# A change to a kernel

A Trainium2 kernel in Tile for eight cores. Each change is traced through the code before it is run; then its result is given, and at the end why.

## The inputs

From the reference program:

~~~python
D_MODEL = 1024
BATCH = 1
SEQ = 256
DEPTH = 1
MOBA_HEADS = 8
MOBA_HEAD_DIM = 64
MOBA_WIDTH = MOBA_HEADS * MOBA_HEAD_DIM
MOBA_BLOCK = 256
MOBA_TOPK = 3
MOBA_Q_CHUNK = 16
ROPE_THETA = 10000.0
GLA_HEADS = 4
GLA_DK = D_MODEL // 4
GLA_DV = D_MODEL // 2
GLA_HEAD_K = GLA_DK // GLA_HEADS
GLA_HEAD_V = GLA_DV // GLA_HEADS
GLA_GATE_RANK = 16
GLA_GATE_NORM = 16.0
GLA_CHUNK = 64
N_BRANCH = 2
RMS_EPS = 1e-6
NEG_INF = -1e30
IN_SPLITS = (
    MOBA_WIDTH, MOBA_WIDTH, MOBA_WIDTH, MOBA_WIDTH,
    GLA_DK, GLA_DK, GLA_DV, GLA_DV,
    GLA_GATE_RANK,
    D_MODEL, D_MODEL,
)
N_IN = sum(IN_SPLITS)
kernel_name = "hybrid_moba_gla_gated_merge"
_drawn_inputs = setup_float32
def setup_float32(seed: int = 0) -> dict:
    key = jax.random.key(0)
    ks = jax.random.split(key, 11)
    nrm = jax.random.normal
    return {
        "x": nrm(ks[0], (BATCH, SEQ, D_MODEL), jnp.float32),
        "norm_in_g": 1.0 + 0.01 * nrm(ks[1], (DEPTH, D_MODEL), jnp.float32),
        "w_in": nrm(ks[2], (DEPTH, D_MODEL, N_IN), jnp.float32) * D_MODEL ** -0.5,
        "b_merge": 0.01 * nrm(ks[3], (DEPTH, N_BRANCH, D_MODEL), jnp.float32),
        "w_gla_fg2": nrm(ks[4], (DEPTH, GLA_GATE_RANK, GLA_DK), jnp.float32) * GLA_GATE_RANK ** -0.5,
        "b_gla_fg": 0.1 * nrm(ks[5], (DEPTH, GLA_DK), jnp.float32),
        "gla_norm_g": 1.0 + 0.01 * nrm(ks[6], (DEPTH, GLA_HEAD_V), jnp.float32),
        "w_proj_a": nrm(ks[7], (DEPTH, MOBA_WIDTH, D_MODEL), jnp.float32) * MOBA_WIDTH ** -0.5,
        "w_proj_b": nrm(ks[8], (DEPTH, GLA_DV, D_MODEL), jnp.float32) * GLA_DV ** -0.5,
        "w_out": nrm(ks[9], (DEPTH, D_MODEL, D_MODEL), jnp.float32) * D_MODEL ** -0.5,
        "norm_f_g": 1.0 + 0.01 * nrm(ks[10], (D_MODEL,), jnp.float32),
    }
def setup_float32(seed=0):
    import zlib
    import numpy as np
    out = dict(_drawn_inputs(seed))
    spreads = {}
    factors = {'norm_in_g': 8.0,
     'b_merge': 43.487,
     'b_gla_fg': 4.095,
     'gla_norm_g': 60.027,
     'norm_f_g': 34.052}
    for name, (base, spread) in spreads.items():
        noise = np.random.default_rng([zlib.crc32(name.encode()), seed]).standard_normal(out[name].shape)
        drawn = base * np.exp(spread * noise) if base else spread * noise
        out[name] = __import__('jax').numpy.asarray(drawn.astype(out[name].dtype))
    for name, factor in factors.items():
        out[name] = (out[name] * factor).astype(out[name].dtype)
    return out
def setup_inputs():
    return {k: jnp.asarray(v).astype(jnp.bfloat16) for k, v in setup_float32(0).items()}
~~~

## The kernel

This version passes the check below.

~~~python
import ml_dtypes
import numpy as np
import concourse.bass as bass
from concourse import mybir
F32 = mybir.dt.float32
BF = mybir.dt.bfloat16
U16 = mybir.dt.uint16
ACT = mybir.ActivationFunctionType
ALU = mybir.AluOpType
AX = mybir.AxisListType
GROUPS = [list(range(8))]
COLS8 = ("core_a", "core_b", "hbm")
HEAD4 = ("core_a", "core_b")
EMAX = 2.0**115
def input_shard_spec():
    return {
        "w_proj_a": (None, None, COLS8),
        "w_proj_b": (None, None, COLS8),
        "w_out": (None, None, COLS8),
        "b_merge": (None, None, COLS8),
        "w_gla_fg2": (None, None, HEAD4),
        "b_gla_fg": (None, HEAD4),
        "gla_norm_g": (None, "hbm"),
        "norm_f_g": (COLS8,),
    }
def _rope_tables():
    half = 32
    inv = 1.0 / (10000.0 ** (np.arange(half, dtype=np.float64) / half))
    ang = np.arange(256, dtype=np.float64)[None, :] * inv[:, None]
    cos, sin = np.cos(ang), np.sin(ang)
    c = np.concatenate([cos, cos], 0)
    s = np.concatenate([sin, -sin], 0)
    tab = np.stack([np.concatenate([c * 0.125, c], 0), np.concatenate([s * 0.125, s], 0)], 1)
    return tab.astype(ml_dtypes.bfloat16)
def kernel(tc, ins, outs):
    nc = tc.nc
    x, out = ins["x"][0], outs[0][0]
    rope = nc.inline_tensor(_rope_tables(), name="rope_tab")
    W = ins["w_in"][0].rearrange("(p k) n -> p k n", k=8)
    V, A, G, PE, SP = nc.vector, nc.scalar, nc.gpsimd, nc.tensor, nc.sync
    mm = PE.matmul
    with (
        tc.sbuf_pool(name="sb", bufs=1) as sb,
        tc.psum_pool(name="ps", bufs=8) as pp,
        tc.manual_schedule(),
    ):
        def ps(shape, dt=F32):
            return pp.tile(shape, dt, tag="ps", name="pst")
        def T(shape, dt, name):
            return sb.tile(shape, dt, name=name)
        OAB = T([128, 8, 256], BF, "OAB")
        M = T([128, 8, 256], BF, "M")
        F = T([128, 8, 256], BF, "F")
        SQ = T([128, 8, 2], F32, "SQ")
        xt = [T([128, 1024], BF, f"xt{i}") for i in range(2)]
        g_in = T([128, 8], BF, "g_in")
        w_gf = T([128, 8, 32], BF, "w_gf")
        w_gqk = T([128, 8, 128], BF, "w_gqk")
        w_mqk = T([128, 8, 128], BF, "w_mqk")
        w_gv = T([128, 8, 128], BF, "w_gv")
        w_mv = T([128, 8, 64], BF, "w_mv")
        w_gate = T([128, 8, 128], BF, "w_gate")
        w_ga = T([128, 8, 128], BF, "w_ga")
        w_gb = T([128, 8, 128], BF, "w_gb")
        rt = T([128, 2, 256], BF, "rt")
        cst = T([128, 2, 384], BF, "cst")
        wpab = T([128, 8, 128], BF, "wpab")
        wo = T([128, 8, 128], BF, "wo")
        xres = T([128, 2, 128], BF, "xres")
        wfg = T([128, 64], BF, "wfg")
        bfg = T([128, 64], BF, "bfg")
        gng = T([128, 1], BF, "gng")
        bm = T([128, 2], BF, "bm")
        gf = T([128, 128], BF, "gf")
        V.memset(wfg[:], 0.0)
        V.memset(w_gf[:, :, 16:32], 0.0)
        SP.dma_start(out=xt[0][:], in_=x[0:128, :])
        A.dma_start(out=g_in[:], in_=ins["norm_in_g"][0].rearrange("(p k) -> p k", k=8))
        A.dma_start(out=xt[1][:], in_=x[128:256, :])
        A.dma_start(out=bfg[:], in_=ins["b_gla_fg"][0].partition_broadcast(128))
        A.preload_act_table_set("natural_log_exp_and_others")
        pid = SP.partition_id()
        par = pid % 2
        head = pid // 2
        SP.dma_start(out=w_gf[:, :, 0:16], in_=W[:, :, 3584:3600])
        def wload(tile, specs):
            at = 0
            for off, n in specs:
                SP.dma_start(out=tile[:, :, at : at + n], in_=W[:, :, bass.ds(off, n)])
                at += n
        wload(w_gqk, [(head * 64 + 2048, 64), (head * 64 + 2304, 64)])
        wload(w_mqk, [(pid * 64, 64), (pid * 64 + 512, 64)])
        SP.dma_start(out=rt[:], in_=rope[:, :, :])
        wload(w_gate, [(pid * 64 + 1536, 64), (pid * 64 + 3072, 64)])
        wload(w_gv, [(pid * 64 + 2560, 64), (head * 128 + 64 - par * 64 + 2560, 64)])
        wload(w_mv, [(pid * 64 + 1024, 64)])
        SP.dma_start(out=gng[64:128, :], in_=ins["gla_norm_g"][0].rearrange("(p o) -> p o", o=1))
        SP.dma_start(out=bm[:], in_=ins["b_merge"][0].rearrange("b p -> p b"))
        wload(w_gb, [(pid * 128 + 4624, 128)])
        wload(w_ga, [(pid * 128 + 3600, 128)])
        SP.dma_start(out=gf[:], in_=ins["norm_f_g"][:].partition_broadcast(128))
        SP.dma_start(out=wpab[0:64], in_=ins["w_proj_a"][0].rearrange("(k p) n -> p k n", p=64))
        SP.dma_start(out=wpab[64:128], in_=ins["w_proj_b"][0].rearrange("(k p) n -> p k n", p=64))
        SP.dma_start(out=xres[:], in_=x.rearrange("(a p) d -> p a d", p=128)[:, :, bass.ds(pid * 128, 128)])
        ones = T([128, 128], BF, "ones")
        ident = T([128, 128], BF, "ident")
        onesf = T([128, 128], F32, "onesf")
        perm = T([128, 128], BF, "perm")
        tri = T([128, 128], BF, "tri")
        zero = T([128, 512], BF, "zero")
        V.memset(zero[:], 0.0)
        G.memset(ones[:], 1.0)
        G.affine_select(out=ident[:], in_=ones[:], pattern=[[-1, 128]], compare_op=ALU.is_equal, fill=0.0, base=0, channel_multiplier=1)
        for g in range(4):
            G.dma_start(out=wfg[32 * g : 32 * g + 16, :], in_=ins["w_gla_fg2"][0])
        V.memset(onesf[:], 1.0)
        epsb = T([128, 1], F32, "epsb")
        V.memset(epsb[:], 1e-6)
        eps64 = T([128, 1], F32, "eps64")
        V.memset(eps64[:], 64e-6)
        qb_ = T([64, 256], BF, "qb_")
        kb_ = T([64, 256], BF, "kb_")
        V.memset(qb_[:], 0.0)
        V.memset(kb_[:], 0.0)
        Ab = T([128, 3, 128], BF, "Ab")
        V.memset(Ab[:], 0.0)
        vm = T([128, 2, 64], BF, "vm")
        def warm(n, w=512):
            t = ps([128, w])
            for _ in range(n):
                mm(t[:], zero[:, 0:128], zero[:, 0:w], start=True, stop=True, skip_group_check=True)
        warm(5)
        pv = perm[:].rearrange("p (b h i) -> p b h i", b=2, h=2)
        iv = ident[:].rearrange("p (b h i) -> p b h i", b=2, h=2)
        G.tensor_copy(pv[:, :, 0, :], iv[:, :, 1, :])
        G.tensor_copy(pv[:, :, 1, :], iv[:, :, 0, :])
        G.affine_select(out=tri[:], in_=zero[:, 0:128], pattern=[[-1, 128]], compare_op=ALU.is_ge, fill=-1e30, base=0, channel_multiplier=1)
        with tc.collective(replica_groups=GROUPS, shared_outs=[OAB[:], M[:], F[:], SQ[:]], sems=5) as cc:
            s1, s2, s3, s4, s5 = cc.sems
            sel = G.affine_select
            cq, ck = cst[:, 0], cst[:, 1]
            mid = T([128, 128], BF, "mid")
            upto = cq[:, 256:384]
            past = ck[:, 256:384]
            def blk(ap, side, w):
                return ap.rearrange("p (n h w) -> p n h w", h=2, w=w)[:, :, side, :]
            def tri3(ap, w):
                return ap.rearrange("p (n w) -> p n w", w=w)
            sel(out=upto, in_=ones[:], pattern=[[1, 128]], compare_op=ALU.is_ge, fill=0.0, base=0, channel_multiplier=-1)
            sel(out=tri3(mid[:], 32), in_=tri3(ones[:], 32), pattern=[[32, 4], [0, 32]], compare_op=ALU.is_ge, fill=0.0, base=15, channel_multiplier=-1)
            G.tensor_tensor(cq[:, 0:128], upto, mid[:], ALU.subtract)
            G.tensor_tensor(ck[:, 0:128], mid[:], upto, ALU.subtract)
            sel(out=past, in_=ones[:], pattern=[[-1, 128]], compare_op=ALU.is_ge, fill=0.0, base=-1, channel_multiplier=1)
            for w, at in ((64, 128), (32, 192)):
                n = 64 // w
                sel(out=tri3(cq[:, at : at + 64], w), in_=blk(upto, 1, w), pattern=[[-2 * w, n], [0, w]], compare_op=ALU.is_ge, fill=0.0, base=-w, channel_multiplier=1)
                sel(out=tri3(ck[:, at : at + 64], w), in_=blk(past, 0, w), pattern=[[2 * w, n], [0, w]], compare_op=ALU.is_ge, fill=0.0, base=w - 1, channel_multiplier=-1)
            hT = T([128, 8, 256], BF, "hT")
            G8 = T([128, 8, 128], BF, "G8")
            ssq = T([128, 2], F32, "ssq")
            rstd = T([128, 2], F32, "rstd")
            lnx = T([128, 2], F32, "lnx")
            junk = T([128, 1024], BF, "junk")
            R = T([128, 256], F32, "R")
            dg = T([128, 2, 128], F32, "dg")
            rb = ps([128, 256])
            gfp = ps([128, 256])
            V.tensor_copy(G8[:], g_in[:].unsqueeze(2).to_broadcast([128, 8, 128]))
            for i in range(2):
                xv = xt[i][:].rearrange("t (p k) -> t k p", k=8)
                for h in range(2):
                    tp = ps([128, 4, 128], BF)
                    ks = slice(4 * h, 4 * h + 4)
                    for k in range(4):
                        PE.transpose(tp[:, k, :], xv[:, 4 * h + k, :], ident[:])
                    V.tensor_tensor(hT[:, ks, 128 * i : 128 * i + 128], tp[:], G8[:, ks], ALU.mult)
            A.activation(junk[:], xt[0][:], ACT.Square, accum_out=ssq[:, 0:1])
            A.activation(junk[:], xt[1][:], ACT.Square, accum_out=ssq[:, 1:2])
            A.activation(lnx[:], ssq[:], ACT.Ln, bias=epsb[:], scale=1.0 / 1024)
            A.activation(rstd[:], lnx[:], ACT.Exp, scale=-0.5)
            for i in range(2):
                A.mul(dg[:, i, :], ident[:], rstd[:, i : i + 1])
            gfT = T([128, 256], BF, "gfT")
            for i in range(2):
                tk = slice(128 * i, 128 * i + 128)
                for k in range(2):
                    for g in range(4):
                        mm(gfp[32 * g : 32 * g + 32, tk], w_gf[:, 2 * g + k, :], hT[:, 2 * g + k, tk], start=(k == 0), stop=(k == 1), tile_position=(0, 32 * g), skip_group_check=True)
            V.tensor_copy(gfT[:], gfp[:])
            def projT(w, n, between=None, at=4):
                t = ps([n, 256])
                for k in range(8):
                    if between and k == at:
                        between()
                    mm(t[:], w[:, k, :], hT[:, k, :], start=(k == 0), stop=(k == 7))
                return t
            def projN(w, n, evac):
                for i in range(2):
                    t = ps([128, n])
                    for k in range(8):
                        mm(t[:], hT[:, k, 128 * i : 128 * i + 128], w[:, k, :], start=(k == 0), stop=(k == 7))
                    evac(i, t)
            gngf = T([128, 1], F32, "gngf")
            nbm = T([128, 2], F32, "nbm")
            zp = [ps([128, 64]) for _ in range(2)]
            def zmm():
                for i in range(2):
                    mm(zp[i][:], gfT[:, 128 * i : 128 * i + 128], wfg[:], start=True, stop=True)
                for i in range(2):
                    mm(rb[:, 128 * i : 128 * i + 128], onesf[:], dg[:, i, :], start=True, stop=True)
            gqkp = projT(w_gqk, 128, zmm)
            z = T([128, 2, 64], F32, "z")
            za = T([128, 2, 64], F32, "za")
            L = T([128, 2, 64], BF, "L")
            for i in range(2):
                V.scalar_tensor_tensor(z[:, i], zp[i][:], rstd[:, i : i + 1], bfg[:], ALU.mult, ALU.add)
            A.activation(za[:], z[:], ACT.Abs)
            V.tensor_copy(R[:], rb[:])
            V.tensor_scalar(z[:], z[:], 0.0, None, ALU.min)
            A.activation(za[:], za[:], ACT.Exp, scale=-1.0)
            A.activation(za[:], za[:], ACT.Ln, bias=1.0)
            gqk = T([128, 256], BF, "gqk")
            V.tensor_tensor(L[:], z[:], za[:], ALU.subtract)
            V.tensor_tensor(gqk[:], gqkp[:], R[:], ALU.mult)
            mqkp = projT(w_mqk, 128)
            mqk = T([128, 256], BF, "mqk")
            A.copy(mqk[:], mqkp[:])
            RT = T([128, 2, 256], BF, "RT")
            t12 = T([128, 2, 256], BF, "t12")
            G.tensor_tensor(RT[:], rt[:], R[:].unsqueeze(1).to_broadcast([128, 2, 256]), ALU.mult)
            G.tensor_copy(gngf[64:128, :], gng[64:128, :])
            G.tensor_scalar(nbm[:], bm[:], -1.0, None, ALU.mult)
            El = T([128, 256], BF, "El")
            Ev = T([128, 384], BF, "Ev")
            Dl = ps([128, 256])
            Dv = ps([128, 384])
            sides = [slice(0, 64), slice(64, 128)]
            for i in range(2):
                for a, pr in enumerate(sides):
                    mm(Dl[pr, 128 * i : 128 * i + 128], L[:, i], cst[:, a, 0:128], start=True, stop=True)
            A.activation(El[:], Dl[:], ACT.Exp, scale=1.0 / 16)
            for i in range(2):
                for a, pr in enumerate(sides):
                    o = Dv[pr, 0:256].rearrange("p (l t w) -> p t l w", l=2, t=2)[:, i]
                    mm(o, L[:, i], cst[:, a, 128:256], start=True, stop=True)
            for a, pr in enumerate(sides):
                mm(Dv[pr, 256:384], L[:, 1 - a], cst[:, a, 256:384], start=True, stop=True)
            A.activation(Ev[:], Dv[:], ACT.Exp, scale=1.0 / 16)
            V.tensor_tensor(t12[:], mqk[:].unsqueeze(1).to_broadcast([128, 2, 256]), RT[:], ALU.mult)
            qkp = [ps([64, 256]) for _ in range(2)]
            qkr = [T([64, 256], BF, f"qkr{s}") for s in range(2)]
            def rotary():
                for a, pr in enumerate(sides):
                    mm(qkp[a][:], ident[:, pr], t12[:, 0, :], start=True, stop=False)
                    mm(qkp[a][:], perm[:, pr], t12[:, 1, :], start=False, stop=True)
            gtp = projT(w_gate, 128, rotary)
            zg = T([128, 256], F32, "zg")
            eg = T([128, 256], F32, "eg")
            Gt = T([128, 256], F32, "Gt")
            for a in range(2):
                A.copy(qkr[a][:], qkp[a][:])
            qr, kr = qkr
            ql = T([64, 256], BF, "ql")
            kl = T([64, 256], BF, "kl")
            qa_ = T([64, 128], BF, "qa_")
            ka_ = T([64, 128], BF, "ka_")
            qc_ = T([64, 128], BF, "qc_")
            kc_ = T([64, 128], BF, "kc_")
            def v4(ap, w, side):
                return ap.rearrange("p (n h w) -> p n h w", h=2, w=w)[:, :, side, :]
            def v3(ap, w):
                return ap.rearrange("p (n w) -> p n w", w=w)
            V.tensor_scalar(El[:], El[:], EMAX, 1.0 / EMAX, ALU.min, ALU.max)
            V.tensor_tensor(ql[:], El[0:64, :], gqk[0:64, :], ALU.mult)
            V.tensor_tensor(kl[:], El[64:128, :], gqk[64:128, :], ALU.mult)
            V.tensor_tensor(v4(qb_[:], 64, 1), v3(Ev[0:64, 0:128], 64), v4(gqk[0:64, :], 64, 1), ALU.mult)
            V.tensor_tensor(v4(kb_[:], 64, 0), v3(Ev[64:128, 0:128], 64), v4(gqk[64:128, :], 64, 0), ALU.mult)
            V.tensor_tensor(v3(qc_[:], 32), v3(Ev[0:64, 128:256], 32), v4(gqk[0:64, :], 32, 1), ALU.mult)
            V.tensor_tensor(v3(kc_[:], 32), v3(Ev[64:128, 128:256], 32), v4(gqk[64:128, :], 32, 0), ALU.mult)
            V.tensor_tensor(qa_[:], Ev[0:64, 256:384], gqk[0:64, 128:256], ALU.mult)
            V.tensor_tensor(ka_[:], Ev[64:128, 256:384], gqk[64:128, 0:128], ALU.mult)
            V.tensor_tensor(zg[:], gtp[:], R[:], ALU.mult)
            A.activation(eg[:], zg[:], ACT.Exp, scale=-1.0)
            Sp = ps([128, 384])
            mm(Sp[:, 0:128], ident[:], tri[:], start=True, stop=False, skip_group_check=True)
            mm(Sp[:, 256:384], ident[:], tri[:], start=False, stop=False, skip_group_check=True)
            mm(Sp[:, 0:128], qr[:, 0:128], kr[:, 0:128], start=False, stop=False, skip_group_check=True)
            mm(Sp[:, 128:256], qr[:, 128:256], kr[:, 0:128], start=False, stop=False, skip_group_check=True)
            mm(Sp[:, 256:384], qr[:, 128:256], kr[:, 128:256], start=False, stop=True, skip_group_check=True)
            Ap = ps([128, 3, 128])
            mm(Ap[:, 0, :], kb_[:, 0:128], qb_[:, 0:128], start=True, stop=False, skip_group_check=True)
            mm(Ap[:, 2, :], kb_[:, 128:256], qb_[:, 128:256], start=False, stop=False, skip_group_check=True)
            mm(Ap[:, 1, :], ka_[:], qa_[:], start=False, stop=False, skip_group_check=True)
            for t in range(2):
                for j in range(2):
                    c = 32 * (2 * t + j)
                    mm(Ap[64 * j : 64 * j + 32, 2 * t, 64 * j + 32 : 64 * j + 64], kc_[:, c : c + 32], qc_[:, c : c + 32], start=False, stop=False, skip_group_check=True)
                for j in range(4):
                    c = 32 * (4 * t + j)
                    mm(Ap[32 * j : 32 * j + 32, 2 * t, 32 * j : 32 * j + 32], kl[:, c : c + 32], ql[:, c : c + 32], start=False, stop=(t == 1 and j == 3), skip_group_check=True)
            nmx = T([128, 2], F32, "nmx")
            lsum = T([128, 2], F32, "lsum")
            rl = T([128, 2], F32, "rl")
            Pb = T([128, 384], BF, "Pb")
            parts = ((0, 128), (128, 384))
            def pexp(i):
                a0, a1 = parts[i]
                A.activation(Pb[:, a0:a1], Sp[:, a0:a1], ACT.Exp, bias=nmx[:, i : i + 1], accum_out=lsum[:, i : i + 1])
            for i, (a0, a1) in enumerate(parts):
                V.tensor_reduce(nmx[:, i : i + 1], Sp[:, a0:a1], AX.X, ALU.max, negate=True)
            V.tensor_scalar(eg[:], eg[:], 2.0**60, None, ALU.min)
            A.copy(Ab[:, 1, :], Ap[:, 1, :])
            for t in (0, 2):
                V.copy_predicated(Ab[:, t, :], upto.bitcast(U16), Ap[:, t, :])
            pexp(0)
            pexp(1)
            vg = T([128, 2, 128], BF, "vg")
            def gvout(i, t):
                if i == 0:
                    V.tensor_scalar(vg[:, i, :], t[:], rstd[:, i : i + 1], None, ALU.mult)
                else:
                    A.activation(eg[:], eg[:], ACT.Ln, bias=1.0)
                    A.mul(vg[:, i, :], t[:], rstd[:, i : i + 1])
            projN(w_gv, 128, gvout)
            A.activation(eg[:], eg[:], ACT.Exp, scale=-1.0)
            for i, (a0, a1) in enumerate(parts):
                V.reciprocal(rl[:, i : i + 1], lsum[:, i : i + 1])
                V.tensor_scalar(Pb[:, a0:a1], Pb[:, a0:a1], rl[:, i : i + 1], None, ALU.mult)
            V.tensor_tensor(Gt[:], zg[:], eg[:], ALU.mult)
            zz = T([128, 2, 256], F32, "zz")
            def sig1(j):
                V.tensor_tensor(zz[:, j], gp[j][:], R[:], ALU.mult)
                A.activation(zz[:, j], zz[:, j], ACT.Exp, scale=-1.0, bias=nbm[:, j : j + 1])
            def sig2(j):
                V.tensor_scalar(zz[:, j], zz[:, j], 2.0**60, None, ALU.min)
                A.activation(zz[:, j], zz[:, j], ACT.Ln, bias=1.0)
                A.activation(zz[:, j], zz[:, j], ACT.Exp, scale=-1.0)
            obp = ps([128, 256])
            mm(obp[:], vg[:, 0, :], Ab[:, 0:2, :], start=True, stop=False, skip_group_check=True)
            mm(obp[:, 128:256], vg[:, 1, :], Ab[:, 2, :], start=False, stop=True, skip_group_check=True)
            sq = T([128, 256], BF, "sq")
            A.activation(sq[:], obp[:], ACT.Square)
            PT = T([128, 384], BF, "PT")
            PTp = ps([128, 384], BF)
            for j in range(3):
                PE.transpose(PTp[:, 128 * j : 128 * j + 128], Pb[:, 128 * j : 128 * j + 128], ident[:])
            V.tensor_copy(PT[:], PTp[:])
            ssp = ps([128, 256])
            def mvout(i, t):
                A.mul(vm[:, i], t[:], rstd[:, i : i + 1])
                if i == 0:
                    mm(ssp[:], ones[:], sq[:], start=True, stop=True)
            projN(w_mv, 64, mvout)
            lno = T([128, 256], F32, "lno")
            ro = T([128, 256], F32, "ro")
            obg = T([128, 256], F32, "obg")
            oa = T([64, 256], BF, "oa")
            ob = T([128, 256], BF, "ob")
            oap = ps([64, 256])
            def pv():
                mm(oap[:], vm[:, 0, :], PT[:, 0:256], start=True, stop=False, skip_group_check=True)
                mm(oap[:, 128:256], vm[:, 1, :], PT[:, 256:384], start=False, stop=True, skip_group_check=True)
            gp_b = projT(w_gb, 128, pv)
            gp = [projT(w_ga, 128), gp_b]
            A.activation(lno[64:128, :], ssp[64:128, :], ACT.Ln, bias=eps64[64:128, :], scale=1.0 / 128)
            A.activation(ro[64:128, :], lno[64:128, :], ACT.Exp, scale=-0.5)
            V.scalar_tensor_tensor(obg[64:128, :], obp[0:64, :], gngf[64:128, :], Gt[64:128, :], ALU.mult, ALU.mult)
            V.tensor_tensor(ob[64:128, :], obg[64:128, :], ro[64:128, :], ALU.mult)
            V.tensor_tensor(oa[:], oap[:], Gt[0:64, :], ALU.mult)
            mg = T([128, 256], BF, "mg")
            fin = T([128, 256], BF, "fin")
            sqf = T([128, 2], F32, "sqf")
            inc2 = cc.remote_dma_broadcast_einops(OAB[64:128], ob[64:128, :], remote_sem=s2, repeat="R p t -> S p R t")
            inc1 = cc.remote_dma_broadcast_einops(OAB[0:64], oa[:], remote_sem=s1, repeat="R p t -> S p R t")
            G.dma_start(out=wo[:], in_=ins["w_out"][0].rearrange("(k p) n -> p k n", p=128))
            sig1(1)
            sig2(1)
            sig1(0)
            sig2(0)
            ym = T([128, 2, 256], BF, "ym")
            yp = [ps([128, 256]) for _ in range(2)]
            for j in (1, 0):
                pr = sides[j]
                cc.wait_inc((s1, s2)[j], (inc1, inc2)[j], acquire=[OAB[pr]])
                for r in range(8):
                    mm(yp[j][:], wpab[pr, r, :], OAB[pr, r, :], start=(r == 0), stop=(r == 7))
                V.tensor_tensor(ym[:, j], yp[j][:], zz[:, j], ALU.mult)
            V.tensor_tensor(mg[:], ym[:, 0], ym[:, 1], ALU.add)
            inc3 = cc.remote_dma_broadcast_einops(M[:], mg[:], remote_sem=s3, repeat="R p t -> S p R t")
            cc.wait_inc(s3, inc3, acquire=[M[:]])
            warm(7)
            op = [ps([128, 128]) for _ in range(2)]
            for i in range(2):
                mm(op[i][:], ident[:], xres[:, i], start=True, stop=False)
            for i in range(2):
                for r in range(8):
                    mm(op[i][:], M[:, r, 128 * i : 128 * i + 128], wo[:, r, :], start=False, stop=(r == 7))
                A.activation(junk[:, 0:128], op[i][:], ACT.Square, accum_out=sqf[:, i : i + 1])
                V.tensor_tensor(fin[:, 128 * i : 128 * i + 128], op[i][:], gf[:], ALU.mult)
            inc5 = cc.remote_dma_broadcast_einops(SQ[:], sqf[:], remote_sem=s5, repeat="R p t -> S p R t")
            inc4 = cc.remote_dma_broadcast_einops(F[:], fin[:], remote_sem=s4, repeat="R p t -> S p R t")
            cc.wait_inc(s5, inc5, acquire=[SQ[:]])
            tot = T([128, 2], F32, "tot")
            lnf = T([128, 2], F32, "lnf")
            rf = T([128, 2], F32, "rf")
            V.tensor_reduce(tot[:], SQ[:].rearrange("p r i -> p i r"), AX.X, ALU.add)
            A.activation(lnf[:], tot[:], ACT.Ln, bias=epsb[:], scale=1.0 / 1024)
            A.activation(rf[:], lnf[:], ACT.Exp, scale=-0.5)
            cc.wait_inc(s4, inc4, acquire=[F[:]])
        yo = T([128, 2, 1024], BF, "yo")
        for i, r0, eng, q in ((0, 0, V, SP), (1, 0, A, A), (0, 4, V, SP), (1, 4, V, SP)):
            src = F[:, r0 : r0 + 4, 128 * i : 128 * i + 128]
            cs = slice(128 * r0, 128 * r0 + 512)
            dst = yo[:, i, cs].rearrange("p (r d) -> p r d", r=4)
            if eng is V:
                V.tensor_scalar(dst, src, rf[:, i : i + 1], None, ALU.mult)
            else:
                A.mul(dst, src, rf[:, i : i + 1])
            q.dma_start(out=out[128 * i : 128 * i + 128, cs], in_=yo[:, i, cs])
~~~

## The check

Each version is built for the chip and then run in the instruction-level simulator with its race detector on. The run must end, and the outputs must be finite and agree with the reference within bounds. A version can fail by a data race, a semaphore race, a deadlock, NaN or inf, wrong values, a read of memory that it has not written, or a refusal by the build. The simulator fills memory that was never written with NaN and refuses most reads of bytes that still belong to an earlier tile. Tile gives a tile its slot at its first write; tiles of one tag take their slots in the order in which the code first writes them, while other ready work may be reordered; a deadlock over slots is found when the kernel is built.

## Change 1, to the kernel above

~~~diff
--- before.py
+++ after.py
@@ -201,7 +201,7 @@
                         mm(t[:], hT[:, k, 128 * i : 128 * i + 128], w[:, k, :], start=(k == 0), stop=(k == 7))
                     evac(i, t)
             gngf = T([128, 1], F32, "gngf")
-            nbm = T([128, 2], F32, "nbm")
+            bmf = T([128, 2], F32, "bmf")
             zp = [ps([128, 64]) for _ in range(2)]
             def zmm():
                 for i in range(2):
@@ -229,7 +229,7 @@
             t12 = T([128, 2, 256], BF, "t12")
             G.tensor_tensor(RT[:], rt[:], R[:].unsqueeze(1).to_broadcast([128, 2, 256]), ALU.mult)
             G.tensor_copy(gngf[64:128, :], gng[64:128, :])
-            G.tensor_scalar(nbm[:], bm[:], -1.0, None, ALU.mult)
+            G.tensor_copy(bmf[:], bm[:])
             El = T([128, 256], BF, "El")
             Ev = T([128, 384], BF, "Ev")
             Dl = ps([128, 256])
@@ -309,48 +309,39 @@
             for i, (a0, a1) in enumerate(parts):
                 V.tensor_reduce(nmx[:, i : i + 1], Sp[:, a0:a1], AX.X, ALU.max, negate=True)
             V.tensor_scalar(eg[:], eg[:], 2.0**60, None, ALU.min)
+            pexp(0)
             A.copy(Ab[:, 1, :], Ap[:, 1, :])
+            pexp(1)
+            A.activation(eg[:], eg[:], ACT.Ln, bias=1.0)
+            A.activation(eg[:], eg[:], ACT.Exp, scale=-1.0)
             for t in (0, 2):
                 V.copy_predicated(Ab[:, t, :], upto.bitcast(U16), Ap[:, t, :])
-            pexp(0)
-            pexp(1)
             vg = T([128, 2, 128], BF, "vg")
             def gvout(i, t):
+                V.tensor_scalar(vg[:, i, :], t[:], rstd[:, i : i + 1], None, ALU.mult)
                 if i == 0:
-                    V.tensor_scalar(vg[:, i, :], t[:], rstd[:, i : i + 1], None, ALU.mult)
-                else:
-                    A.activation(eg[:], eg[:], ACT.Ln, bias=1.0)
-                    A.mul(vg[:, i, :], t[:], rstd[:, i : i + 1])
+                    for j in range(2):
+                        V.reciprocal(rl[:, j : j + 1], lsum[:, j : j + 1])
             projN(w_gv, 128, gvout)
-            A.activation(eg[:], eg[:], ACT.Exp, scale=-1.0)
             for i, (a0, a1) in enumerate(parts):
-                V.reciprocal(rl[:, i : i + 1], lsum[:, i : i + 1])
                 V.tensor_scalar(Pb[:, a0:a1], Pb[:, a0:a1], rl[:, i : i + 1], None, ALU.mult)
             V.tensor_tensor(Gt[:], zg[:], eg[:], ALU.mult)
             zz = T([128, 2, 256], F32, "zz")
-            def sig1(j):
+            def sig(j):
                 V.tensor_tensor(zz[:, j], gp[j][:], R[:], ALU.mult)
-                A.activation(zz[:, j], zz[:, j], ACT.Exp, scale=-1.0, bias=nbm[:, j : j + 1])
-            def sig2(j):
-                V.tensor_scalar(zz[:, j], zz[:, j], 2.0**60, None, ALU.min)
-                A.activation(zz[:, j], zz[:, j], ACT.Ln, bias=1.0)
-                A.activation(zz[:, j], zz[:, j], ACT.Exp, scale=-1.0)
+                A.activation(zz[:, j], zz[:, j], ACT.Sigmoid, bias=bmf[:, j : j + 1])
             obp = ps([128, 256])
             mm(obp[:], vg[:, 0, :], Ab[:, 0:2, :], start=True, stop=False, skip_group_check=True)
             mm(obp[:, 128:256], vg[:, 1, :], Ab[:, 2, :], start=False, stop=True, skip_group_check=True)
             sq = T([128, 256], BF, "sq")
             A.activation(sq[:], obp[:], ACT.Square)
             PT = T([128, 384], BF, "PT")
+            projN(w_mv, 64, lambda i, t: A.mul(vm[:, i], t[:], rstd[:, i : i + 1]))
+            ssp = ps([128, 256])
+            mm(ssp[:], ones[:], sq[:], start=True, stop=True)
             PTp = ps([128, 384], BF)
             for j in range(3):
                 PE.transpose(PTp[:, 128 * j : 128 * j + 128], Pb[:, 128 * j : 128 * j + 128], ident[:])
-            V.tensor_copy(PT[:], PTp[:])
-            ssp = ps([128, 256])
-            def mvout(i, t):
-                A.mul(vm[:, i], t[:], rstd[:, i : i + 1])
-                if i == 0:
-                    mm(ssp[:], ones[:], sq[:], start=True, stop=True)
-            projN(w_mv, 64, mvout)
             lno = T([128, 256], F32, "lno")
             ro = T([128, 256], F32, "ro")
             obg = T([128, 256], F32, "obg")
@@ -364,7 +355,9 @@
             gp = [projT(w_ga, 128), gp_b]
             A.activation(lno[64:128, :], ssp[64:128, :], ACT.Ln, bias=eps64[64:128, :], scale=1.0 / 128)
             A.activation(ro[64:128, :], lno[64:128, :], ACT.Exp, scale=-0.5)
+            A.preload_act_table_set("sigmoid_and_others")
             V.scalar_tensor_tensor(obg[64:128, :], obp[0:64, :], gngf[64:128, :], Gt[64:128, :], ALU.mult, ALU.mult)
+            V.tensor_copy(PT[:], PTp[:])
             V.tensor_tensor(ob[64:128, :], obg[64:128, :], ro[64:128, :], ALU.mult)
             V.tensor_tensor(oa[:], oap[:], Gt[0:64, :], ALU.mult)
             mg = T([128, 256], BF, "mg")
@@ -373,10 +366,9 @@
             inc2 = cc.remote_dma_broadcast_einops(OAB[64:128], ob[64:128, :], remote_sem=s2, repeat="R p t -> S p R t")
             inc1 = cc.remote_dma_broadcast_einops(OAB[0:64], oa[:], remote_sem=s1, repeat="R p t -> S p R t")
             G.dma_start(out=wo[:], in_=ins["w_out"][0].rearrange("(k p) n -> p k n", p=128))
-            sig1(1)
-            sig2(1)
-            sig1(0)
-            sig2(0)
+            sig(1)
+            sig(0)
+            A.preload_act_table_set("natural_log_exp_and_others")
             ym = T([128, 2, 256], BF, "ym")
             yp = [ps([128, 256]) for _ in range(2)]
             for j in (1, 0):
~~~

### Trace

1. The hunks in order.
   - Hunk 1: tile `nbm` [128,2] F32 is replaced by `bmf`, same shape.
   - Hunk 2: the GpSimd negation of `bm` becomes a GpSimd `tensor_copy` into `bmf`.
   - Hunk 3: `pexp(0)` and `pexp(1)` move around `A.copy(Ab[:, 1, :], ...)`. The Ln and Exp of `eg` move ahead of the `copy_predicated` pair. `gvout` scales both halves on VectorE and computes both reciprocals at i == 0. `sig1`/`sig2` become one `sig` using `ACT.Sigmoid`. `projN(w_mv, ...)` and the `ssp` matmul move ahead of the three transposes into `PTp`. `V.tensor_copy(PT[:], PTp[:])` leaves this place.
   - Hunk 4: a table preload is added, and `V.tensor_copy(PT[:], PTp[:])` reappears after the `obg` instruction.
   - Hunk 5: four sigmoid calls become `sig(1)`, `sig(0)` and a preload back to the ln/exp set.

2. `bmf`. Does every reader of the old name follow? The only reader of `nbm` was in `sig1`, and that line is gone. `bias=bmf[:, j : j + 1]` reads a [128,1] F32 column written whole by `G.tensor_copy(bmf[:], bm[:])`, whose source `bm` is loaded by the SP DMA. Both operands are in SBUF, which GpSimd may access. The sign agrees: the old chain gave 1/(1+exp(-(zz+b))), and `Sigmoid` of zz + b is the same quantity. Closed.

3. `pexp` order. `pexp(i)` reads `nmx[:, i]` and `Sp[:, a0:a1]`. Both `tensor_reduce` calls and the final `Sp` matmul precede it in the code. `Pb` columns 0:128 and 128:384 are written by i = 0 and 1, with `lsum` columns 0 and 1. The interposed `A.copy` reads `Ap[:, 1, :]`, a different PSUM tile. Nothing here reads early.

4. `eg`. Its chain is now Exp(-zg), the VectorE min with 2^60, Ln(1+eg), Exp(-eg), then `Gt = zg * eg`. The min line stands before `pexp(0)`, so the Ln sees the clamped value. At the cap, Ln gives about 41.6 and the last Exp a small positive number. It stays finite, and `Gt` comes after both.

5. `gvout` and `rl`. At i = 0, `vg[:, 0]` is written, then `rl[:, 0]` and `rl[:, 1]` from `lsum[:, 0]` and `lsum[:, 1]`, both finished by the earlier `pexp` calls in code order. At i = 1, `vg[:, 1]` is written. The loop after `projN` uses `rl[:, 0]` on `Pb[:, 0:128]` and `rl[:, 1]` on `Pb[:, 128:384]`. One PSUM tensor input per VectorE instruction respects the skill's PSUM page. The inner `for j` does not collide with `i`. Nothing fails.

6. The `w_mv` projection and `ssp`. The lambda writes `vm[:, 0]` and `vm[:, 1]` by `A.mul` from PSUM. The `ssp` matmul reads `sq`, written by `A.activation(sq[:], obp[:], ACT.Square)` before it. The transposes read `Pb` columns 0:128, 128:256 and 256:384, all normalised by then. The `PTp` tile is BF with matching BF inputs.

7. `PT`. Who writes these bytes before their first read? `PT = T([128, 384], BF, "PT")` only makes the tile. The lines touching it are:
   - in `pv`: `mm(oap[:], vm[:, 0, :], PT[:, 0:256], start=True, ...)`
   - in `pv`: `mm(oap[:, 128:256], vm[:, 1, :], PT[:, 256:384], ...)`
   - after the change: `V.tensor_copy(PT[:], PTp[:])`, located after the `obg` line.

   `pv` is not deferred past that copy. `gp_b = projT(w_gb, 128, pv)` passes it as `between` with `at=4`. In `projT`, k = 0, 1, 2, 3 each issue a matmul into `gp_b`; at k = 4 the test `if between and k == at` calls `pv()`, which emits the two `oap` matmuls; then k = 4 to 7 follow. This whole call is emitted before `gp = [projT(w_ga, 128), gp_b]`, before `lno`, `ro`, the preload and `obg`.

8. Could the dependency tracker order the copy ahead of the reads anyway? The read is recorded first and the write second, so the relation between them is write-after-read: the VectorE copy must wait for the `oap` matmuls. No earlier instruction writes `PT`: there is no memset of it, in contrast to `qb_`, `kb_` and `Ab`, and the name "PT" occurs in no other `T` call. In the earlier version the copy stood directly after the transposes, ahead of the `projT(w_gb, ...)` call. The `oap` matmuls therefore take a moving operand of 256 and then 128 columns that nothing has written, on every schedule. `PT` may not even have a slot then, since a slot comes with the first write.

9. What would follow if the read were let through? The fill is NaN. `oap` would be NaN, `oa = oap * Gt` would carry it into the broadcast to `OAB[0:64]`, then `yp[0]`, `mg` and the output. The cause remains the unwritten read, met ahead of any output.

10. PSUM slots. Does the longer life of `PTp` starve the eight? First writes at the end run `obp`, mv0, mv1, `ssp`, `PTp`, `gp_b` (k = 0), `oap` (k = 4), `gp_a`. That is eight tiles, with mv0 and mv1 freed by the `A.mul` pair. Next come the two `yp` tiles: `obp` is released by `obg` and `sq`, and mv0 is already free. Then the warm tile and the two `op` tiles need three more slots: mv1 is free too, `ssp` is freed by `lno` and `PTp` by the moved copy. None of these releases depends on a matmul that comes after it. No cycle appears.

11. `sig` and tables. `sig(1)` reads `gp[1]`, which is `gp_b`, and `sig(0)` reads `gp[0]`; `R` is already written. The ScalarE page warns that a function absent from the active set yields garbage without a fault. Here the preload of `sigmoid_and_others` precedes both sigmoids and the return to the ln/exp set precedes the `Square`, Ln and Exp of the tail. The ln/exp calls for `lno` and `ro` come before the first switch. `zz[:, j]` is written by VectorE, then rewritten by ScalarE, and read by `ym` afterwards.

12. Weighing. One fault is certain on every schedule: the two `oap` matmuls read `PT` before its only writer, which is ordered behind them. NaN in the output would be a later consequence of the same read. Deadlock over slots and wrong sigmoid tables were closed in steps 10 and 11. The forecast is a failure by a read of memory never written.

Verdict before the run: it reads memory that it has not written, or goes out of bounds (chance of passing: 2 in 100).

### Result

The version read memory that it had not written, or went out of bounds.

~~~text
concourse.bass_interp.WorkerFailure: Worker process crashed during simulation: 1 (exit code 1), 2 (exit code 1), 3 (exit code 1), 4 (exit code 1), 5 (exit code 1), 6 (exit code 1), 7 (exit code 1), 8 (exit code 1)
Worker 1 raised RuntimeError: Attempt to read data for sbuf tensor PT_433 (id: 82) accessed memory that's uninitialized
(The other workers' errors are in this exception's `raised`, and on stderr.)
~~~

## Trying a fix

Steps 7 and 8 found this fault: the uninitialized sbuf tensor PT_433 (id: 82) in the message of worker 1 is `PT`, read by the two `oap` matmuls in `pv`. The moved `V.tensor_copy(PT[:], PTp[:])` must return ahead of `projT(w_gb, 128, pv)`, after the three transposes.

~~~diff
--- before.py
+++ after.py
@@ -343,4 +343,5 @@
             for j in range(3):
                 PE.transpose(PTp[:, 128 * j : 128 * j + 128], Pb[:, 128 * j : 128 * j + 128], ident[:])
+            V.tensor_copy(PT[:], PTp[:])
             lno = T([128, 256], F32, "lno")
             ro = T([128, 256], F32, "ro")
@@ -358,5 +359,4 @@
             A.preload_act_table_set("sigmoid_and_others")
             V.scalar_tensor_tensor(obg[64:128, :], obp[0:64, :], gngf[64:128, :], Gt[64:128, :], ALU.mult, ALU.mult)
-            V.tensor_copy(PT[:], PTp[:])
             V.tensor_tensor(ob[64:128, :], obg[64:128, :], ro[64:128, :], ALU.mult)
             V.tensor_tensor(oa[:], oap[:], Gt[0:64, :], ALU.mult)
~~~

The copy now writes all 384 columns of `PT` after the transposes and before either `oap` matmul, so both reads wait for it. `PTp` is released earlier, and from `obp` to `gp_a` at most eight PSUM tiles are live, so no slot cycle appears. What remains is the part the first fault hid: `Sigmoid` under the switched table set and its agreement with the reference. The preloads bracket both calls and the sign is right, which leaves a small risk. Chance of passing: 92 in 100.

The patched version passed the check.

The pass confirms that with the copy emitted after the transposes and ahead of `projT(w_gb, 128, pv)` nothing reads `PT` unwritten, and that the outputs of the version with the sigmoid and its two preloads agree with the reference within bounds; it was not run on a chip. The patch cures the fault. It gives up the late place of the copy behind `obg` in VectorE's order and keeps the rest of change 1. Any place between the transposes and `projT(w_gb, 128, pv)` looks as good by the code.

## Why change 1 failed

The code's order decides the case: a read recorded before a write makes the write wait, and no wait can supply the data. The check's rule against unwritten reads turns that into a failure. Before change 1 the copy stood straight after the transposes, so the `oap` matmuls depended on it.

A chip would be harmed too (not run): the matmuls would take whatever bytes lie in `PT`, and `oa` would carry them into `OAB[0:64]`.

The trace in hindsight. Steps 7 and 8 decided it and hold: the first followed `pv` through `between`, the second showed that dependency tracking cannot repair the order.

Recounted: the eight PSUM tiles of step 10, the columns 0:256 and 256:384 of step 7, and about 41.6 for the Ln in step 4 agree with the code.

Step 9's spread of NaN was not run, since the simulator stopped at the read. The failing version reached the simulator, and a deadlock over slots is found at the build, so step 10's finding of no cycle is borne out. The patched version keeps the sigmoid and preload lines of step 11 and passes.

To carry over. When a change moves a write, such as the evacuation of a PSUM tile, to a later place, find every reader that needs its data, including those in a callback that a helper runs part-way through its own loop, and check that the write is still emitted before each of them.
